# A change to a kernel

A Trainium2 kernel in Tile. Each change is traced through the code before it is run; then its result is given, and at the end why.

## The inputs

From the reference program:

~~~python
D_MODEL = 2048
BATCH = 1
SEQ = 512
DEPTH = 2
N_MIXERS = 2
N_FOX = (DEPTH + 1) // 2
N_RWKV = DEPTH // 2
FOX_HEAD_DIM = 64
FOX_HEADS = D_MODEL // FOX_HEAD_DIM
Q_BLOCK = 128
RWKV_HEAD_DIM = 64
RWKV_HEADS = D_MODEL // RWKV_HEAD_DIM
DECAY_LORA = max(32, int(round(1.8 * math.sqrt(D_MODEL) / 32)) * 32)
ICLR_LORA = max(32, int(round(1.8 * math.sqrt(D_MODEL) / 32)) * 32)
VRES_LORA = max(32, int(round(1.3 * math.sqrt(D_MODEL) / 32)) * 32)
N_SHIFT_MIX = 6
NORM_EPS = 1e-6
LNX_EPS = 64e-5
kernel_name = "fox_rwkv7_interleaved_adaln_trunk"
_drawn_inputs = setup_inputs
def setup_inputs(seed: int = 0) -> dict:
    key = jax.random.key(seed)
    ks = iter(jax.random.split(key, 40))
    D, H = D_MODEL, FOX_HEADS
    def nrm(shape, scale):
        return jax.random.normal(next(ks), shape, jnp.float32) * scale
    def uni(shape, lo, hi):
        return jax.random.uniform(next(ks), shape, jnp.float32, minval=lo, maxval=hi)
    return {
        "x": nrm((BATCH, SEQ, D), 1.0),
        "c": nrm((BATCH, D), 1.0),
        "norm_w": 1.0 + nrm((DEPTH, D), 0.02),
        "w_mod": nrm((DEPTH, D, 3 * D), D ** -0.5),
        "b_mod": nrm((DEPTH, 3 * D), 0.02),
        "fox_w_in": nrm((N_FOX, D, 4 * D + H), D ** -0.5),
        "fox_b_f": uni((N_FOX, H), 1.0, 4.0),
        "fox_q_norm_w": 1.0 + nrm((N_FOX, FOX_HEAD_DIM), 0.02),
        "fox_k_norm_w": 1.0 + nrm((N_FOX, FOX_HEAD_DIM), 0.02),
        "fox_w_out": nrm((N_FOX, D, D), D ** -0.5),
        "rwkv_mu": uni((N_RWKV, N_SHIFT_MIX, D), 0.0, 1.0),
        "rwkv_w_in": nrm((N_RWKV, 4, D, D), D ** -0.5),
        "rwkv_w0": uni((N_RWKV, D), -6.0, -1.0),
        "rwkv_w1": nrm((N_RWKV, D, DECAY_LORA), D ** -0.5),
        "rwkv_w2": nrm((N_RWKV, DECAY_LORA, D), 0.5 * DECAY_LORA ** -0.5),
        "rwkv_a0": nrm((N_RWKV, D), 0.1),
        "rwkv_a1": nrm((N_RWKV, D, ICLR_LORA), D ** -0.5),
        "rwkv_a2": nrm((N_RWKV, ICLR_LORA, D), 0.5 * ICLR_LORA ** -0.5),
        "rwkv_v0": nrm((N_RWKV, D), 0.1),
        "rwkv_v1": nrm((N_RWKV, D, VRES_LORA), D ** -0.5),
        "rwkv_v2": nrm((N_RWKV, VRES_LORA, D), 0.5 * VRES_LORA ** -0.5),
        "rwkv_k_k": 0.85 + nrm((N_RWKV, D), 0.02),
        "rwkv_k_a": 1.0 + nrm((N_RWKV, D), 0.02),
        "rwkv_r_k": nrm((N_RWKV, RWKV_HEADS, RWKV_HEAD_DIM), 0.1),
        "rwkv_lnx_w": 1.0 + nrm((N_RWKV, D), 0.02),
        "rwkv_lnx_b": nrm((N_RWKV, D), 0.02),
        "rwkv_w_out": nrm((N_RWKV, D, D), D ** -0.5),
    }
def setup_inputs(seed=0):
    import zlib
    import numpy as np
    out = dict(_drawn_inputs(seed))
    spreads = {}
    factors = {'norm_w': 3.114,
     'fox_q_norm_w': 8.0,
     'fox_k_norm_w': 8.0,
     'rwkv_a0': 3.169,
     'rwkv_v0': 2.924,
     'rwkv_lnx_w': 40.631,
     'rwkv_lnx_b': 39.123,
     'rwkv_k_k': 4.902,
     'rwkv_k_a': 2.676}
    for name, (base, spread) in spreads.items():
        noise = np.random.default_rng([zlib.crc32(name.encode()), seed]).standard_normal(out[name].shape)
        drawn = base * np.exp(spread * noise) if base else spread * noise
        out[name] = __import__('jax').numpy.asarray(drawn.astype(out[name].dtype))
    for name, factor in factors.items():
        out[name] = (out[name] * factor).astype(out[name].dtype)
    return out
~~~

## The kernel

This version passes the check below. Parts that the changes do not touch are left out, as marked.

~~~python
from contextlib import ExitStack, contextmanager
from heapq import heappop, heappush
import numpy as np
import concourse.bass as bass
import concourse.tile as tile
from concourse import mybir
from concourse.masks import make_identity
F = mybir.dt.float32
R = mybir.dt.float32r
AF = mybir.ActivationFunctionType
OP = mybir.AluOpType
AX = mybir.AxisListType
PSUM = bass.MemoryType.PSUM
DRAM = bass.MemoryType.DRAM
P = 128
T = 512
D = 2048
KT = D // P
WK = 4
H = 32
DH = 64
C = 64
NCH = T // C
LW, LA_, LV = 96, 96, 64
NS0 = 32 + 5 * P
NS1 = 6 * P
NL = LW + LA_ + LV
EDEC = float(np.exp(-0.5))
LN2 = float(np.log(2.0))
V_NW, V_BM, V_MU = 0, 2, 8
V_W0, V_A0, V_V0, V_KK, V_KA, V_RK, V_LW, V_LB = 14, 15, 16, 17, 18, 19, 20, 21
V_C = 22
NV = 23
def wtiles(w):
    n = w.shape[1] // P
    return np.ascontiguousarray(w.reshape(KT, P, n, P).transpose(2, 1, 0, 3))
def lay(x, c, norm_w, w_mod, b_mod, fox_w_in, fox_b_f, fox_q_norm_w, fox_k_norm_w,
# ... lines 38 to 61 left out
    o["qkw"] = ac(np.stack([np.tile(fox_q_norm_w[0], 2), np.tile(fox_k_norm_w[0], 2)], 1))
    o["bf"] = ac(fox_b_f.T)
    return {k: ac(v, dtype=np.float32) for k, v in o.items()}
class InOrder:
    def __init__(self, tc, engine):
        self.tc, self.engine, self.on, self.last, self.clock = tc, engine, False, None, None
    def __getattr__(self, name):
        f = getattr(self.engine, name)
        def issue(*a, **k):
            with ExitStack() as s:
                if self.on and self.last is not None:
                    s.enter_context(self.tc.issue_after(self.last.ins))
                self.last = f(*a, **k)
            if self.clock and name in ("matmul", "transpose"):
                o, n = a[0], 1
                for d in o.shape[1:]:
                    n *= d
                self.clock.t += (1 if a[2].dtype == R else 4) * n * o.shape[0] / P / 2400
            return self.last
        return issue
    @contextmanager
    def behind(self):
        on, self.on = self.on, True
        yield
        self.on = on
class Flow:
    def __init__(self):
        self.t, self.n, self.heap = 0, 0, []
    def start(self, at, task):
        self.n += 1
        heappush(self.heap, (at, self.n, task))
    def run(self):
        while self.heap and self.heap[0][0] <= self.t:
            at, _, task = heappop(self.heap)
            d = next(task, None)
            if d is not None:
                self.start(max(at, self.t - 0.8) + d, task)
    def drain(self):
        while self.heap:
            self.t = max(self.t, self.heap[0][0])
            self.run()
def body(ctx, tc, a, out, dbg=None, stop=0):
    nc = tc.nc
    pe, act, dve, pool, sp = (InOrder(tc, e) for e in (nc.tensor, nc.scalar, nc.vector,
                                                       nc.gpsimd, nc.sync))
    dbg = dbg or {}
    cp = ctx.enter_context(tc.tile_pool(name="cp", bufs=1))
    wp = ctx.enter_context(tc.tile_pool(name="wp", bufs=4))
# ... lines 110 to 112 left out
    def act_pool(name, bufs):
        ast.close()
        cur["a"] = ast.enter_context(tc.tile_pool(name=name, bufs=bufs, side="right",
                                                   reuse_waits="tile"))
    pst = ExitStack()
    ctx.callback(pst.close)
    def psum(name, **tags):
        pst.close()
        cur["p"] = pst.enter_context(tc.tile_pool(name=name, bufs=1, space=PSUM,
                                                  reuse_waits="tile"))
        cur["t"] = tags
        assert sum(tags.values()) <= 8
    dr = ctx.enter_context(tc.tile_pool(name="dr", bufs=1, space=DRAM))
    def bank(tag, bufs=None):
        return cur["p"].tile([P, T], F, tag=tag, bufs=cur["t"][tag], name=tag)
    vecs = cp.tile([P, NV, KT], F, name="vecs")
    sp.dma_start(vecs, a["vecs"])
    qkw = cp.tile([P, 2], F, name="qkw")
    bf = cp.tile([32, 1], F, name="bf")
    ident = cp.tile([P, P], F, name="ident")
    make_identity(nc, ident)
    blk = cp.tile([P, P], F, name="blk")
# ... lines 135 to 137 left out
    onesD = cp.tile([P, P], F, name="onesD")
    pool.memset(onesD, 1.0 / D)
    eps = cp.tile([P, 1], F, name="eps")
    pool.memset(eps, 1e-6)
    one = cp.tile([P, 1], F, name="one")
# ... lines 143 to 145 left out
    qwn = cp.tile([P, 1], F, name="qwn")
    pool.tensor_scalar(qwn, qkw[:, 0:1], DH ** -0.5, None, op0=OP.mult)
    bsc = cp.tile([P, 2, KT], F, name="bsc")
    for l in range(2):
        pool.tensor_scalar(bsc[:, l, :], vecs[:, V_BM + 3 * l + 1, :], 1.0, None, op0=OP.add)
    mraw = cp.tile([P, 6, 2 * KT], F, name="mraw")
    shift = cp.tile([P, 2, KT], F, name="shift")
    scale = cp.tile([P, 2, KT], F, name="scale")
    gate = cp.tile([P, 2, KT], F, name="gate")
    lneps = cp.tile([P, 1], F, name="lneps")
    pool.memset(lneps, 64e-5)
    nfloor = cp.tile([P, 1], F, name="nfloor")
    pool.memset(nfloor, -2.0 ** 26 * 1e-24 / DH)
    floor = cp.tile([P, 1], F, name="floor")
    pool.memset(floor, 2.0 ** 26 * 1e-24 / DH)
    oka = cp.tile([P, KT], F, name="oka")
    pool.tensor_scalar(oka, vecs[:, V_KA, :], -1.0, 1.0, op0=OP.mult, op1=OP.add)
    lnb = cp.tile([P, 1], F, name="lnb")
    pool.memset(lnb, 10.0 * LN2)
    center = cp.tile([P, P], F, name="center")
    pool.tensor_tensor(out=center, in0=ident, in1=blk, op=OP.subtract)
    blkr = cp.tile([P, P], R, name="blkr")
    act.activation(blkr, blk, AF.Copy)
    centerr = cp.tile([P, P], R, name="centerr")
    act.activation(centerr, center, AF.Copy)
    vfT = dr.tile([KT, P, T], F, name="vfT")
    x1d = dr.tile([KT, P, T], F, name="x1d")
    qrow = dr.tile([4, H, T], F, name="qrow")
    krow = dr.tile([4, H, T], F, name="krow")
    h1d = dr.tile([KT, P, T + 1], F, name="h1d")
    atd = dr.tile([KT, P, NCH, C], F, name="atd")
    bkd = dr.tile([KT, P, 2, NCH, C], F, name="bkd")
    qtd = dr.tile([KT, P, NCH, C], F, name="qtd")
    mld = dr.tile([4, P, 32, 32], F, name="mld")
    qld = dr.tile([4, P, 32, 32], F, name="qld")
    kTd = dr.tile([KT, P, T], F, name="kTd")
    ipd = dr.tile([KT, P, T], F, name="ipd")
    aad = dr.tile([KT, P, T], F, name="aad")
    svd = dr.tile([KT, P, T], F, name="svd")
    rTd = dr.tile([KT, P, T], F, name="rTd")
    vvd = dr.tile([KT, P, T], F, name="vvd")
    vtd = dr.tile([KT, T, P], F, name="vtd")
    ypd = dr.tile([KT, P, T], F, name="ypd")
    gd = dr.tile([KT, P, T], F, name="gd")
    mxd = dr.tile([3, KT, P, T], F, name="mxd")
    ogd = dr.tile([KT, P, T], F, name="ogd")
    zrd = dr.tile([KT, P, T], F, name="zrd")
    def act_hi(hi, src):
        act.activation(hi, src, AF.Copy)
    def split(hi, lo, src):
        act_hi(hi, src)
        dve.tensor_tensor(out=lo, in0=src, in1=hi, op=OP.subtract)
    def new_act(k):
        hi = cur["a"].tile([P, T], R, tag="hi", name="hi")
        lo = cur["a"].tile([P, T], R, tag="lo", name="lo")
        return hi, lo
    def wload(src, nk, m, tag="", pool_=None, bufs=None):
        q = pool_ or wp
        raw = q.tile([P, nk, m], F, tag="raw" + tag, name="raw", bufs=bufs or (3 if q is wp else None))
        sp.dma_start(raw, src)
        hi = q.tile([P, nk, m], R, tag="whi" + tag, name="whi", bufs=bufs)
        lo = q.tile([P, nk, m], R, tag="wlo" + tag, name="wlo", bufs=bufs)
        split(hi, lo, raw)
        return hi, lo
    def mm3(o, w, k, x, first, last, m0=0, m1=P):
        wh, wl = w
        xh, xl = x
        pe.matmul(o, wh[:, k, m0:m1], xh, start=first, stop=False)
        pe.matmul(o, wl[:, k, m0:m1], xh, start=False, stop=False)
        pe.matmul(o, wh[:, k, m0:m1], xl, start=False, stop=last)
    def proj(src, A):
        o = bank("pj")
        for h in range(0, KT, WK):
            w = wload(src[:, h:h + WK, :], WK, P)
            for k in range(WK):
                mm3(o, w, k, A[h + k], h + k == 0, h + k == KT - 1)
        return o
    mdone = set()
    def mod_unit(mp, cb, l, part, t):
        for h in range(2):
            s = slice(h * D // 2, (h + 1) * D // 2)
            w = mp.tile([P, D // 2], F, tag="wm", name="wm", bufs=3)
# ... lines 228 to 241 left out
    def silu_c(mp):
        cb = mp.tile([P, D], F, name="cb", bufs=1)
        cs = mp.tile([P, KT], F, name="cs", bufs=1)
        i = act.activation(cs, vecs[:, V_C], AF.Silu)
        return cb, cs, i
    def table(name, after):
        with tc.issue_after(after.ins):
            i = act.preload_act_table_set(name)
        return tc.issue_after(i.ins)
    def rstd_of(q, src, e, ev, tag, refine=True, bufs=None):
        r = q.tile([P, T], F, tag=tag, name=tag, bufs=bufs)
        act.activation(r, src, AF.Ln, bias=e)
        act.activation(r, r, AF.Exp, scale=-0.5)
        if refine:
            u = q.tile([P, T], F, tag=tag + "u", name=tag + "u", bufs=1)
            dve.scalar_tensor_tensor(out=u, in0=src, scalar=ev, in1=r, op0=OP.add, op1=OP.mult)
            dve.scalar_tensor_tensor(out=u, in0=u, scalar=-0.5, in1=r, op0=OP.mult, op1=OP.mult)
            dve.scalar_tensor_tensor(out=r, in0=u, scalar=1.5, in1=r, op0=OP.add, op1=OP.mult)
        return r
    def load(q, src, tag, shape=(P, T), bufs=None):
        t = q.tile(list(shape), F, tag=tag, name=tag, bufs=bufs)
        sp.dma_start(t, src)
        return t
    freed, spent = set(), set()
    PLEAD = 4
    def backbone(fl, tiles, at, ready, ends, pairs=(), lead=6):
# ... lines 268 to 282 left out
        def fetch(n):
            i, h = parts[n]
            raw = wp.tile([P, WK, P], F, tag="raw", name="raw", bufs=3)
# ... lines 286 to 289 left out
            hi = wp.tile([P, WK, P], R, tag="whi", name="whi")
            lo = wp.tile([P, WK, P], R, tag="wlo", name="wlo")
# ... lines 292 to 295 left out
        def ending(task, i):
            yield from task
            freed.add(i)
# ... lines 299 to 328 left out
    NZ = 9
    A = []
    act_pool("ap0", 16)
    psum("ps0", pj=2, ss=1, S=2, tr=2, pv=1)
    with ExitStack() as s0:
        lq = s0.enter_context(tc.tile_pool(name="lq", bufs=2, reuse_waits="tile"))
# ... lines 335 to 337 left out
        zq = zst.enter_context(tc.tile_pool(name="zs", bufs=1, side="right", reuse_waits="tile"))
        cbp = cst.enter_context(tc.tile_pool(name="cb", bufs=1, side="right", reuse_waits="tile"))
        zs = [zq.tile([P, T], F, name=f"zs{i}") for i in range(NZ)]
        with tc.tile_pool(name="st0", bufs=2, reuse_waits="tile") as q:
# ... lines 342 to 344 left out
            for k in range(KT):
                x = q.tile([P, T], F, tag=f"r{k}", name=f"x{k}", bufs=1)
# ... lines 347 to 349 left out
            for k in range(KT):
                sq = q.tile([P, T], F, tag=("sq", "sq", "xn", "zt")[k % 4], name="sq",
# ... lines 352 to 370 left out
            for k in range(KT):
# ... lines 372 to 375 left out
                xn = q.tile([P, T], F, tag="xn", name="xn")
# ... lines 377 to 386 left out
                for j in range(NZ):
# ... lines 388 to 393 left out
                    else:
                        z = q.tile([P, T], F, tag="zt", name="zt")
                        act.activation(z, o, AF.Copy)
                        pool.tensor_tensor(out=zs[j], in0=zs[j], in1=z, op=OP.add)
        fl = Flow()
# ... lines 399 to 403 left out
        q = sq0.enter_context(tc.tile_pool(name="at", bufs=2, reuse_waits="tile"))
        cmask = q.tile([P, T], F, name="cmask", bufs=1)
# ... lines 406 to 408 left out
        def until(i):
            while i is not None and i not in ends:
                yield 0.2
        def norm(j, i, o, e):
# ... lines 413 to 416 left out
            sq = q.tile([P, T], F, tag="sq", name="sq", bufs=1)
            act.activation(sq, o, AF.Square)
            yield 0.6
            h = q.tile([P, T], R, tag="sqh", name="h", bufs=1)
            l = q.tile([P, T], R, tag="sql", name="l", bufs=1)
# ... lines 422 to 429 left out
            r = q.tile([P, T], F, tag="rs", name="rs", bufs=1)
# ... lines 431 to 433 left out
            u = q.tile([P, T], F, tag="rsu", name="rsu", bufs=1)
# ... lines 435 to 438 left out
            t = q.tile([P, T], F, tag="t", name="t")
# ... lines 440 to 445 left out
        HS = (slice(0, 64), slice(64, 128))
        OFF = [0, 1, 3, 6]
        def gates(fp):
            u, e, lf = (q.tile([P, T], F, tag="Sm", name=n, bufs=3)[0:32] for n in "uel")
# ... lines 450 to 457 left out
            on, cum = (q.tile([P, T], F, tag=f"pT{i}0", name="on", bufs=1)[0:32]
# ... lines 459 to 463 left out
            for i, (sg, row, r0) in enumerate(((1.0, qrow, 2), (-1.0, krow, 0))):
                hr = q.tile([P, T], R, tag=f"k1{i}", name="cr", bufs=1)[0:32]
                pr = q.tile([P, 10 * P], F, tag="pr", name="cs")
# ... lines 467 to 476 left out
        def score(qk, pr, i):
# ... lines 478 to 480 left out
            S = bank("S")
# ... lines 482 to 484 left out
            Sm = q.tile([P, T], F, tag="Sm", name="Sm", bufs=3)
            mx = q.tile([P, 3], F, tag="mx", name="mx", bufs=6)
# ... lines 487 to 494 left out
            rc = q.tile([P, 1], F, tag="rc", name="rc", bufs=4)
            dve.reciprocal(rc, mx[:, 2:3])
            pool.tensor_scalar(pi, pi, rc, 1.0, op0=OP.mult, op1=OP.mult)
        def pair(j):
# ... lines 499 to 501 left out
            qs, ks = (q.tile([68, 2, T], R, tag=n + "2", name=n + "2", bufs=1) for n in "qk")
# ... lines 503 to 505 left out
            for h in range(2):
                s, t = HS[h], HS[1 - h]
                q1, k1 = (q.tile([P, T], R, tag=f"{n}1{h}", name=n + "1", bufs=1)
# ... lines 509 to 524 left out
            for h in range(2):
                prs.append(q.tile([P, 10 * P], F, tag="pr", name="pr"))
# ... lines 527 to 534 left out
            for h in range(2):
                ts = []
                for b in range(4):
# ... lines 538 to 543 left out
                    t = q.tile([P, m], F, tag=f"pT{h}{b}", name="pT", bufs=1)
# ... lines 545 to 559 left out
            t = lq.tile([P, T], F, tag="og", name="og")
# ... lines 561 to 564 left out
        def values(j, o, e):
            yield from until(e)
            vT = q.tile([P, T], F, tag="vT", name="vT", bufs=1)
# ... lines 568 to 574 left out
            v = q.tile([P, 4, P], F, tag="vt", name="vt")
# ... lines 576 to 578 left out
        def first():
            t = lq.tile([P, T], F, tag="z", name="k0")
            act.activation(t, st[2], AF.Copy)
            fl.start(fl.t, norm(0, 0, st[1], None))
            fl.start(fl.t + 0.4, gates(st[0]))
            yield 4
            fl.start(fl.t, norm(0, 1, t, None))
            fl.start(fl.t, values(0, st[3], None))
            yield 4
            fl.start(fl.t, norm(1, 0, st[4], None))
            yield 3
            fl.start(fl.t, norm(1, 1, st[5], None))
        def zfin(j, o, e):
            yield from until(e)
            z = q.tile([P, T], F, tag="zt", name="zt", bufs=2)
            act.activation(z, o, AF.Copy)
            yield 0.6
            pool.tensor_tensor(out=zs[j], in0=zs[j], in1=z, op=OP.add)
            yield 1.5
            sp.dma_start(zrd[j], zs[j])
        def mods(us):
            for u in us:
                fl.start(fl.t, mod_unit(q, cb, *u))
                yield MOD
        def zed(j, o, e):
            z = lq.tile([P, T], F, tag="z", name="z")
# ... lines 605 to 636 left out
        def gatings():
# ... lines 638 to 643 left out
            xp.append(s0.enter_context(tc.tile_pool(name="x1", bufs=1)))
            gz.append(gst.enter_context(tc.tile_pool(name="gz", bufs=1, reuse_waits="tile")))
# ... lines 646 to 650 left out
        def halve(k, g):
            G.append(new_act(k))
            act_hi(G[k][0], g)
            yield 0.6
            dve.tensor_tensor(out=G[k][1], in0=g, in1=G[k][0], op=OP.subtract)
            ready.add((id(G), k))
        def gathering():
            for k in range(KT - 2):
                while k not in gdone or (id(A), k) not in spent:
                    yield 0.1
                fl.start(fl.t, halve(k, gs[k]))
                yield 0.3
        def output(j, o, e):
            xr = load(lq, a["xT"][j], "z")
            yield from until(e)
            x = xp[0].tile([P, T], F, name=f"x1{j}")
# ... lines 667 to 670 left out
            if j == 0:
                act.preload_act_table_set("natural_log_exp_and_others")
                acc.append(xp[0].tile([P, T], F, name="acc"))
                act.activation(acc[0], x, AF.Square)
            else:
                sq = lq.tile([P, T], F, tag="og", name="sq")
# ... lines 677 to 683 left out
        free = {"g0": 4}
        gs = {}
# ... lines 686 to 688 left out
        pe.clock = fl
# ... lines 690 to 692 left out
        fl.start(0, mods([(0, 2, t) for t in range(KT)] + [(1, 1, t) for t in range(KT)] +
                         [(1, 0, t) for t in range(KT)] + [(1, 2, t) for t in range(KT)]))
# ... lines 695 to 702 left out
        at = {}
# ... lines 704 to 721 left out
        A = []
        ks = [bank(t) for t in ("pj", "pj", "x", "x", "S", "S")]
        with tc.tile_pool(name="st1", bufs=2, reuse_waits="tile") as q:
            for k in range(KT):
                xp = q.tile([P, T + 1], F, tag="xn", name="xn")
# ... lines 727 to 731 left out
                hp = q.tile([P, T + 1], F, tag="hp", name="hp")
# ... lines 733 to 737 left out
                d = q.tile([P, T], F, tag="d", name="d")
                dve.tensor_tensor(out=d, in0=xp[:, 0:T], in1=xn, op=OP.subtract)
                m = q.tile([P, T], F, tag="m", name="m")
# ... lines 741 to 743 left out
                for i, n in ((1, 0), (2, 5)):
                    m = q.tile([P, T], F, tag=f"m{n}", name="m")
# ... lines 746 to 750 left out
    def col(v, j):
        return vecs[:, v, j:j + 1]
    def c3(t):
        return t.rearrange("p (c t) -> p c t", c=NCH)
    fl = Flow()
    NK = KT - len(ks)
    mq = ctx.enter_context(tc.tile_pool(name="mq", bufs=2, reuse_waits="tile"))
    pools = ExitStack()
    ctx.callback(pools.close)
    q = pools.enter_context(tc.tile_pool(name="kq", bufs=2, reuse_waits="tile"))
# ... lines 761 to 764 left out
    ends, ups, vd, qd, rd, yd, zd = (set() for _ in range(7))
    def until(i):
        while i not in ends:
            yield 0.2
    NHP = 5
    free = {"m": NHP, "eN": 1, "bk": 1, "B": 1, "gab": 12, "qt": 5, "half": 4, "prk": 2, "sv": 1, "vf": 2}
    rings = {"S": {}, "x": {}}
    def need(tag):
        r = rings[tag]
        while len(r) > 1 and r[len(r) - 2] > fl.t:
            yield 0.2
        r[len(r)] = 1e9
        return len(r) - 1
    def read(tag, n):
        rings[tag][n] = fl.t + 0.7
    def means(q, w, x, th, tl):
        hi = q.tile([P, T], R, tag=th, name="mhi")
        lo = q.tile([P, T], R, tag=tl, name="mlo")
        act_hi(hi, x)
        yield 0.6
        dve.tensor_tensor(out=lo, in0=x, in1=hi, op=OP.subtract)
        yield 1.8
        n = yield from need("S")
        ss = bank("S")
        pe.matmul(ss, w, hi, start=True, stop=False)
        pe.matmul(ss, w, lo, start=False, stop=True)
        return ss, n
    def take(tag):
        while not free[tag]:
            yield 0.2
        free[tag] -= 1
    def mixed(i, to, old, k, m):
        while len(to) < k or k and (id(old), k - 1) not in spent:
            yield 0.1
        to.append(new_act(k))
        act_hi(to[k][0], m)
        yield 0.5
        e = pool if (k + 1) % (2, 2, 99)[i] == 0 else dve
        e.tensor_tensor(out=to[k][1], in0=m, in1=to[k][0], op=OP.subtract)
        ready.add((id(to), k))
        free["m"] += 1
    def mixing(i, to, old):
        for k in range(KT):
            while (i, k) not in premixed:
                yield 0.2
            yield from take("m")
            fl.start(fl.t + 2, mixed(i, to, old, k, load(mq, mxd[i, k], "hp", bufs=NHP)))
            yield 0.1
    premixed = {(i, k) for i in (1, 2) for k in range(KT)}
    def keep(j, o):
        t = mq.tile([P, T], F, tag="z", name="kt")
        act.activation(t, o, AF.Copy)
        yield 1.5
        sp.dma_start(kTd[j], t)
    lspan = ((0, LW), (LW, LW + LA_), (LW + LA_, NL))
    lb, la = [], []
    def lora_k(q, k):
# ... lines 822 to 826 left out
        wh = q.tile([P, 1, NL], R, tag="whl", name="whl")
        wl = q.tile([P, 1, NL], R, tag="wll", name="wll")
        act_hi(wh[:, 0], raw)
        ns = (1, 4, 3)
        ms = [q.tile([P, T], F, tag=f"m{n}", name="m", bufs=1 + (n == 3)) for n in ns]
        d = q.tile([P, T], F, tag="d", name="d")
        pool.tensor_tensor(out=d, in0=hp[:, 0:T], in1=hp[:, 1:], op=OP.subtract)
        ts = [tuple(q.tile([P, T], R, tag=f"m{x}{n}", name="m" + x) for x in "hl") for n in ns]
# ... lines 835 to 857 left out
    def lora_act(q):
        for o, (m0, m1), fn, nm in zip(lb, lspan, (AF.Tanh, AF.Copy), "wa"):
            t = q.tile([m1 - m0, T], F, tag="t", name="t", bufs=1)
            act.activation(t, o[0:m1 - m0], fn)
            h = q.tile([m1 - m0, T], R, tag=nm + "h", name=nm + "h", bufs=1)
            l = q.tile([m1 - m0, T], R, tag=nm + "l", name=nm + "l", bufs=1)
            split(h, l, t)
            la.append((h, l))
        t = q.tile([2 * LV, T], F, tag="t", name="t", bufs=1)
        o = lb[2][0:LV]
        for i in range(2):
            act.activation(t[i * LV:i * LV + LV], o, AF.Copy)
        h = q.tile([2 * LV, T], R, tag="vh", name="vh", bufs=1)
        l = q.tile([LV, T], R, tag="vl", name="vl", bufs=1)
        act_hi(h, t)
        dve.tensor_tensor(out=l, in0=t[0:LV], in1=h[0:LV], op=OP.subtract)
        la.append((h, l))
    uw = {}
    def lora_w(q, g, n):
        nm, rows = (("w2", LW), ("a2", LA_), ("v2", LV))[n]
        raw = load(q, a[nm][:, g * T:(g + 1) * T], "w2r", (rows, T), bufs=3)
        if n == 2:
            wh = q.tile([2 * LV, T], R, tag="v2h", name="v2h", bufs=2)
        else:
            wh = q.tile([rows, T], R, tag="w2h", name="w2h", bufs=4)
            wl = q.tile([rows, T], R, tag="w2l", name="w2l", bufs=4)
        yield 6.5
        act_hi(wh[0:rows], raw)
        yield 1.2
        if n == 2:
            dve.tensor_tensor(out=wh[LV:], in0=raw, in1=wh[0:LV], op=OP.subtract)
        else:
            dve.tensor_tensor(out=wl, in0=raw, in1=wh, op=OP.subtract)
        yield 1.2
        uw[g, n] = (wh,) if n == 2 else (wh, wl)
    def lora_up(q, j, n):
# ... lines 894 to 903 left out
        t = q.tile([P, T], F, tag="sig", name="sig", bufs=6)
        yield 0.7
        i = act.activation(t, o, AF.Sigmoid, bias=col(v, j))
        if n == 0:
            yield 0.8
            ip = q.tile([P, T], F, tag="ip", name="ip", bufs=3)
# ... lines 910 to 917 left out
    def values(j, o, e):
# ... lines 919 to 923 left out
        sv = load(vq, svd[j], "sv", bufs=1)
# ... lines 925 to 935 left out
        tr = bank("S")
# ... lines 937 to 939 left out
        vt = vq.tile([P, 4, P], F, tag="vt", name="vt", bufs=1)
# ... lines 941 to 947 left out
    gabs, eIs, qts = {}, [], []
    def keys(q, j):
# ... lines 950 to 953 left out
        sq = q.tile([P, T], F, tag="sq", name="sq")
        act.activation(sq, kt, AF.Square, scale=col(V_KK, j))
        eI = eIs[0]
        act.activation(eI[:, :, 1:], c3(ip), AF.Exp, scale=-EDEC)
        yield 2.2
        ss, n = yield from means(q, blkr, sq, "mh", "ml")
        yield 0.7
        t = q.tile([P, T], F, tag="t", name="t")
# ... lines 962 to 966 left out
        eN = q.tile([P, NCH, C], F, tag="eN", name="eN")
        act.activation(eN, c3(ip), AF.Exp, scale=EDEC)
        yield 2
        kk = q.tile([P, NCH, C], F, tag="kk", name="kk")
        dve.scalar_tensor_tensor(out=kk, in0=c3(kt), scalar=col(V_KK, j), in1=c3(t),
                                 op0=OP.mult, op1=OP.mult)
        at = q.tile([P, NCH, C], F, tag="at", name="at", bufs=2)
        yield 0.7
        dve.scalar_tensor_tensor(out=at, in0=kk, scalar=-1.0, in1=eI[:, :, 0:C],
                                 op0=OP.mult, op1=OP.mult)
        yield 0.7
        yield from take("bk")
        bk = q.tile([P, 2, NCH, C], F, tag="bk", name="bk")
        dve.tensor_tensor(out=kk, in0=kk, in1=c3(aa), op=OP.mult)
# ... lines 981 to 992 left out
        yield 1.5
        yield from take("gab")
        gab = q.tile([P, 2, 4, C], F, tag="gab", name="gab", bufs=12)
        for h in range(2):
            s = slice(64 * h, 64 * h + 64)
            n = yield from need("S")
            g = bank("S")
            for c in range(4):
                pe.matmul(g[:, c * P:(c + 1) * P],
                          bk[s, 0, 2 * c:2 * c + 2].rearrange("p c t -> p (c t)"),
                          at[s, 2 * c:2 * c + 2].rearrange("p c t -> p (c t)"),
                          start=True, stop=True)
            yield 0.7
            g3 = g.rearrange("p (c t) -> p c t", c=4)
            act.activation(gab[0:64, h], g3[0:64, :, 0:C], AF.Copy)
            act.activation(gab[64:128, h], g3[64:128, :, C:P], AF.Copy)
            read("S", n)
            yield 0.7
        gabs[j] = gab
        free["bk"] += 1
        yield 1.5
        for p in range(2):
# ... lines 1015 to 1021 left out
        if j % 4 == 3:
            fl.start(fl.t + 1, invert(q, j // 4))
            for i in range(4):
                fl.start(fl.t + (DINV + 8 if j // 4 in DG else INV) + 5 * i,
                         inverse(q, j - 3 + i))
    def invert(q, grp):
        yield 3
        while not md >= set(range(4 * grp, 4 * grp + 4)):
            yield 0.2
        m = q.tile([P, 32, 32], F, tag="lane", name="lane", bufs=2)
        sp.dma_start(m, mld[grp])
        for s in range(1, 31):
            n = 31 - s
            t = q.tile([P, s, n], F, tag="lt", name="lt")
            e = dve if grp in DG else pool
            e.tensor_tensor(out=t, in0=m[:, 0:s, s:s + 1].broadcast_to([P, s, n]),
                               in1=m[:, s:s + 1, s + 1:].broadcast_to([P, s, n]),
                               op=OP.mult)
            e.tensor_tensor(out=m[:, 0:s, s + 1:], in0=m[:, 0:s, s + 1:], in1=t,
                            op=OP.add)
            if grp in DG:
                yield DINV / 30
        pool.affine_select(out=m, in_=m, pattern=[[-1, 32], [1, 32]],
                           compare_op=OP.is_ge, fill=0.0, base=-1, channel_multiplier=0)
        pool.memset(m.rearrange("p s t -> p (s t)")[:, 0:1024:33], 1.0)
        pool.dma_start(qld[grp], m)
    def inverse(q, j):
        yield from take("qt")
        gab = gabs.pop(j)
        qt = qts[j % 5]
        ga = gab.rearrange("p h c t -> p (h c) t")
        RS = (slice(0, 32), slice(32, 64)), (slice(64, 96), slice(96, 128))
        for p in range(2):
            for b in range(2):
                l = 32 * (j % 4) + 16 * p + 8 * b
                sp.dma_start(qt[RS[p][b], :, 32 * b:32 * b + 32],
                             qld[j // 4, l:l + 8].rearrange("c s t -> s c t"))
        yield 9
        t11 = q.tile([P, NCH, 32], F, tag="t11", name="t11", bufs=2)
        for top, low in RS:
            dve.transpose(t11[top], qt[top, :, 0:32])
            yield 0.5
        yield 2
        us = q.tile([P, NCH, 32], F, tag="us", name="us", bufs=2)
        n = yield from need("x")
        u = bank("x")
        for p, (top, low) in enumerate(RS):
            for c in range(NCH):
                pe.matmul(u[low, c * 32:c * 32 + 32], ga[top, c, 32:64], t11[top, c, :],
                          start=True, stop=True, tile_position=(64 * p, 64 * p + 32))
        yield 1
        for top, low in RS:
            act.activation(us[low], u[low, 0:256].rearrange("p (c t) -> p c t", c=NCH),
                           AF.Copy)
            yield 0.6
        read("x", n)
        free["gab"] += 1
        yield 2
        n = yield from need("x")
        x = bank("x")
        for p, (top, low) in enumerate(RS):
            for c in range(NCH):
                pe.matmul(x[top, c * 32:c * 32 + 32], us[low, c, :], qt[low, c, 32:64],
                          start=True, stop=True, tile_position=(64 * p + 32, 64 * p))
        yield 1
        for top, low in RS:
            act.activation(qt[top, :, 32:64], x[top, 0:256].rearrange(
                "p (c t) -> p c t", c=NCH), AF.Copy)
            yield 0.6
        read("x", n)
        yield 1.5
        sp.dma_start(qtd[j], qt)
        qd.add(j)
        free["qt"] += 1
    HS = (slice(0, 64), slice(64, 128))
    OS = (slice(64, 128), slice(0, 64))
    QP, GP, staged = [], [], {}
    HC = NCH // 2
    def stage(q, j):
        eI = q.tile([P, NCH, C + 1], F, tag="eI", name="eI", bufs=2)
        rt = load(q, rTd[j], "rt", bufs=2)
        bk = q.tile([P, NCH, 2, C], F, tag="bk", name="bk", bufs=2)
# ... lines 1104 to 1108 left out
        dec = q.tile([P, NCH], F, tag="dec", name="dec", bufs=3)
        yield from take("prk")
        prk = q.tile([P, NCH, C], F, tag="prk", name="prk", bufs=2)
        sp.dma_start(prk, ipd[j].rearrange("p (c t) -> p c t", c=NCH))
        rv = c3(rt)
        for cc in range(2):
            yield from take("half")
            cs = slice(HC * cc, HC * cc + HC)
            L, SV = ([q.tile([P, HC] + w, F, tag=f"{n}{h}", name=f"{n}{h}", bufs=4)
# ... lines 1118 to 1136 left out
    def stage_half(q, j, cc, L, SV, qp, gp, bk, eI, rv, dec, prk):
# ... lines 1138 to 1144 left out
        for h in range(2):
# ... lines 1146 to 1149 left out
            dve.scalar_tensor_tensor(out=prk[s, cs], in0=L[h][s, :, 1, :],
                                     scalar=vecs[s, V_RK, j:j + 1],
                                     in1=bk[s, cs, 1 - h, :], op0=OP.mult, op1=OP.mult)
            yield 0.6
        yield 0.7
        for h in range(2):
            s, t = HS[h], OS[h]
            n = yield from need("S")
            g = bank("S")
            for c in range(HC):
                pe.matmul(g[:, c * P:(c + 1) * P],
                          bk[s, HC * cc + c].rearrange("p a t -> p (a t)"),
                          L[h][s, c].rearrange("p a t -> p (a t)"), start=True, stop=True)
            yield 0.7
            g3 = g.rearrange("p (c n) -> p c n", c=HC)
            act.activation(L[h][t].rearrange("p c a t -> p c (a t)"), g3[t], AF.Copy)
            act.activation(gp[h][s], g3[s, :, C:], AF.Copy)
            read("S", n)
            pool.affine_select(out=L[h][t], in_=L[h][t], pattern=[[0, HC], [1, 2], [1, C]],
                               compare_op=OP.is_ge, fill=0.0, base=-1,
                               channel_multiplier=-1)
# ... lines 1171 to 1178 left out
        tok = []
        for h in range(2):
            s = HS[h]
            n = yield from need("S")
            tr = bank("S")
            for c in range(HC):
                pe.transpose(tr[:, c * C:(c + 1) * C],
                             bk[s, HC * cc + c].rearrange("p a t -> p (a t)"), ident[s, s])
            yield 0.5
            t = q.tile([P, HC, C], F, tag=f"tok{h}", name="tok", bufs=4)
            act.activation(t.rearrange("p c t -> p (c t)"), tr[:, 0:HC * C], AF.Copy)
            read("S", n)
            tok.append(t)
        staged[j, cc] = L, SV, qp, gp, dec, tok
        if cc == 0:
            return
        vv = load(q, vvd[j], "vv", bufs=1)
# ... lines 1196 to 1199 left out
        bv = q.tile([P, T], F, tag="bv", name="bv", bufs=2)
# ... lines 1201 to 1206 left out
    def hop():
        n = fl.t // HOP
        while fl.t // HOP == n:
            yield 0.1
    def chain(q, j):
        active.add(j)
        y = bank("y")
        for c in range(NCH):
# ... lines 1215 to 1227 left out
            xs = q.tile([P, C], F, tag="xs", name="xs", bufs=4)
# ... lines 1229 to 1243 left out
            if not last:
                for h in range(2):
                    pe.matmul(x[HS[h], 2 * C:3 * C], tok[h][:, i, :], SV[h][:, i, :],
                              start=True, stop=True, skip_group_check=True)
                for h in range(2):
                    s = HS[h]
# ... lines 1250 to 1259 left out
        ys = q.tile([P, T], F, tag="ys", name="ys")
# ... lines 1261 to 1263 left out
        while j not in staged:
# ... lines 1265 to 1268 left out
        dc = q.tile([P, T], F, tag="ys", name="dc")
        sq = q.tile([P, T], F, tag="sq", name="sq", bufs=2)
# ... lines 1271 to 1291 left out
    def recept(j, o, e):
        yield from until(e)
        t = mq.tile([P, T], F, tag="z", name="r")
        act.activation(t, o, AF.Copy)
        yield 1.5
        sp.dma_start(rTd[j], t)
        rd.add(j)
    def gated(j, o, e):
        yield from until(e)
        z = mq.tile([P, T], F, tag="z", name="z")
# ... lines 1302 to 1304 left out
        while j not in yd:
# ... lines 1306 to 1318 left out
    def halve(k, g):
        G.append(new_act(k))
        act_hi(G[k][0], g)
        yield 0.6
        dve.tensor_tensor(out=G[k][1], in0=g, in1=G[k][0], op=OP.subtract)
        ready.add((id(G), k))
    def gated_act(k, g):
        while len(G) < k or k and (id(Az), k - 1) not in spent:
            yield 0.1
        yield from halve(k, g)
        free["m"] += 1
    def gathering():
        for k in range(KT - 2):
            while k not in zd:
                yield 0.2
            yield from take("m")
            fl.start(fl.t + 2.5, gated_act(k, load(mq, gd[k], "hp", bufs=NHP)))
            yield 0.1
    def output(j, o, e):
        yield from take("m")
        x = load(mq, x1d[j], "hp", bufs=NHP)
        yield from until(e)
        dve.scalar_tensor_tensor(out=x, in0=o, scalar=gate[:, 1, j:j + 1], in1=x,
                                 op0=OP.mult, op1=OP.add)
        sp.dma_start(out[j], x)
        free["m"] += 1
    def kept(j, o, e):
        yield from until(e)
        yield from keep(j, o)
    STW = 5
    DG, DINV = (3,), 25
    HOP = 2.15
    INV, KEY = 50, 9.8
    def side(q):
# ... lines 1353 to 1361 left out
        q = pools.enter_context(tc.tile_pool(name="uq", bufs=2, reuse_waits="tile"))
        for n in range(3):
            fl.start(fl.t, lora_w(q, 0, n))
        rmask = q.tile([P, NCH, C], F, name="rmask", bufs=1)
# ... lines 1366 to 1380 left out
        kp = pools.enter_context(tc.tile_pool(name="kp", bufs=1, reuse_waits="tile"))
        eIs.append(kp.tile([P, NCH, C + 1], F, name="eI"))
        for i in range(5):
            qts.append(kp.tile([P, NCH, C], F, name=f"qt{i}"))
# ... lines 1385 to 1396 left out
        rk = pools.enter_context(tc.tile_pool(name="rk", bufs=1, reuse_waits="tile"))
        vqs.append(rk)
        for i in range(4):
            QP.append([rk.tile([P, HC, C], F, name=f"QP{i}{h}") for h in range(2)])
            GP.append([rk.tile([P, HC, C], F, name=f"GP{i}{h}") for h in range(2)])
# ... lines 1402 to 1404 left out
        def stages():
            for j in range(KT):
                while j not in rd:
                    yield 0.2
                yield from stage(rk, j)
# ... lines 1410 to 1425 left out
    at = {}
# ... lines 1427 to 1433 left out
    pe.clock = fl
# ... lines 1435 to 1441 left out
def build(nc, arrays, dbg=(), stop=0):
    a = {k: nc.dram_tensor("in_" + k, v.shape, mybir.dt.from_np(v.dtype),
                           kind="ExternalInput").ap() for k, v in arrays.items()}
    out = nc.dram_tensor("out_0_dram", (KT, P, T), F, kind="ExternalOutput").ap()
    d = {k: nc.dram_tensor("dbg_" + k, s, F, kind="ExternalOutput").ap() for k, s in dbg}
    with tile.TileContext(nc) as tc, ExitStack() as ctx:
        body(ctx, tc, a, out, d, stop)
    return out
def kernel(**inputs):
    import concourse.bacc as bacc
    from concourse.bass_utils import run_bass_kernel_spmd
    arrays = lay(**{k: np.asarray(v) for k, v in inputs.items()})
    nc = bacc.Bacc("TRN2", target_bir_lowering=False, num_devices=1)
    build(nc, arrays)
    r = run_bass_kernel_spmd(nc, [{"in_" + k: v for k, v in arrays.items()}], core_ids=[0])
    o = r.results[0]["out_0_dram"]
    return np.ascontiguousarray(o.reshape(D, T).T)[None]
~~~

## The check

Each version is built for the chip and then run in the instruction-level simulator with its race detector on. The run must end, and the outputs must be finite and agree with the reference within bounds. A version can fail by a data race, a semaphore race, a deadlock, NaN or inf, wrong values, a read of memory that it has not written, or a refusal by the build. The simulator fills memory that was never written with NaN and refuses most reads of bytes that still belong to an earlier tile. Tile gives a tile its slot at its first write; tiles of one tag take their slots in the order in which the code first writes them, while other ready work may be reordered; a deadlock over slots is found when the kernel is built. The race detector takes semaphore waits and drains, with what follows from them, as order. Queue order serves between TensorE's matmuls and transposes, except in the row-tile case below; on another engine it does not order a compute instruction's write after an earlier compute instruction's read, whatever the distance. It also counts as data races, when nothing orders them, two engines on one PSUM bank and 32-partition quadrant, reads included; two matmuls from different row tiles of one tiling mode into one bank and quadrant; and two Pool instructions in which different Q7 cores both read or both write the same 16 partitions, the cores being counted from each operand's start partition. A wait on an engine's compute instruction covers its earlier compute instructions. Most reads of SBUF or PSUM bytes last written under another tensor's name are refused, padding included.

## Change 1, to the kernel above

~~~diff
--- before.py
+++ after.py
@@ -76,7 +76,8 @@
                 o, n = a[0], 1
                 for d in o.shape[1:]:
                     n *= d
-                self.clock.t += (1 if a[2].dtype == R else 4) * n * o.shape[0] / P / 2400
+                w = o.shape[0] if a[1].shape[0] > 64 else o.shape[0] * a[1].shape[0] / P
+                self.clock.t += (1 if a[2].dtype == R else 4) * n * w / P / 2400
             return self.last
         return issue
     @contextmanager
@@ -767,7 +768,7 @@
         while i not in ends:
             yield 0.2
     NHP = 5
-    free = {"m": NHP, "eN": 1, "bk": 1, "B": 1, "gab": 12, "qt": 5, "half": 4, "prk": 2, "sv": 1, "vf": 2}
+    free = {"m": NHP, "eI": 1, "eN": 1, "bk": 1, "B": 1, "gab": 12, "qt": 5, "half": 4, "prk": 2, "sv": 1, "vf": 2}
     rings = {"S": {}, "x": {}}
     def need(tag):
         r = rings[tag]
@@ -775,6 +776,13 @@
             yield 0.2
         r[len(r)] = 1e9
         return len(r) - 1
+    def need2(tag):
+        r = rings[tag]
+        while any(r[i] > fl.t for i in range(max(0, len(r) - 2), len(r))):
+            yield 0.1
+        n = len(r)
+        r[n] = r[n + 1] = 1e9
+        return n, n + 1
     def read(tag, n):
         rings[tag][n] = fl.t + 0.7
     def means(q, w, x, th, tl):
@@ -868,9 +876,10 @@
         for i in range(2):
             act.activation(t[i * LV:i * LV + LV], o, AF.Copy)
         h = q.tile([2 * LV, T], R, tag="vh", name="vh", bufs=1)
-        l = q.tile([LV, T], R, tag="vl", name="vl", bufs=1)
+        l = q.tile([2 * LV, T], R, tag="vl", name="vl", bufs=1)
+        pool.memset(l[LV:].bitcast(F), 0.0)
         act_hi(h, t)
-        dve.tensor_tensor(out=l, in0=t[0:LV], in1=h[0:LV], op=OP.subtract)
+        dve.tensor_tensor(out=l[0:LV], in0=t[0:LV], in1=h[0:LV], op=OP.subtract)
         la.append((h, l))
     uw = {}
     def lora_w(q, g, n):
@@ -953,6 +962,7 @@
         yield 5
         sq = q.tile([P, T], F, tag="sq", name="sq")
         act.activation(sq, kt, AF.Square, scale=col(V_KK, j))
+        yield from take("eI")
         eI = eIs[0]
         act.activation(eI[:, :, 1:], c3(ip), AF.Exp, scale=-EDEC)
         yield 2.2
@@ -974,6 +984,7 @@
         yield 0.7
         dve.scalar_tensor_tensor(out=at, in0=kk, scalar=-1.0, in1=eI[:, :, 0:C],
                                  op0=OP.mult, op1=OP.mult)
+        free["eI"] += 1
         yield 0.7
         yield from take("bk")
         bk = q.tile([P, 2, NCH, C], F, tag="bk", name="bk")
@@ -993,20 +1004,20 @@
         yield 1.5
         yield from take("gab")
         gab = q.tile([P, 2, 4, C], F, tag="gab", name="gab", bufs=12)
+        ns = yield from need2("S")
+        gs = [bank("S") for _ in ns]
+        for c in range(4):
+            for h in range(2):
+                pe.matmul(gs[h][:, c * P:(c + 1) * P],
+                          bk[HS[h], 0, 2 * c:2 * c + 2].rearrange("p c t -> p (c t)"),
+                          at[HS[h], 2 * c:2 * c + 2].rearrange("p c t -> p (c t)"),
+                          start=True, stop=True)
+        yield 0.7
         for h in range(2):
-            s = slice(64 * h, 64 * h + 64)
-            n = yield from need("S")
-            g = bank("S")
-            for c in range(4):
-                pe.matmul(g[:, c * P:(c + 1) * P],
-                          bk[s, 0, 2 * c:2 * c + 2].rearrange("p c t -> p (c t)"),
-                          at[s, 2 * c:2 * c + 2].rearrange("p c t -> p (c t)"),
-                          start=True, stop=True)
-            yield 0.7
-            g3 = g.rearrange("p (c t) -> p c t", c=4)
+            g3 = gs[h].rearrange("p (c t) -> p c t", c=4)
             act.activation(gab[0:64, h], g3[0:64, :, 0:C], AF.Copy)
             act.activation(gab[64:128, h], g3[64:128, :, C:P], AF.Copy)
-            read("S", n)
+            read("S", ns[h])
             yield 0.7
         gabs[j] = gab
         free["bk"] += 1
@@ -1021,9 +1032,9 @@
         md.add(j)
         if j % 4 == 3:
             fl.start(fl.t + 1, invert(q, j // 4))
-            for i in range(4):
-                fl.start(fl.t + (DINV + 8 if j // 4 in DG else INV) + 5 * i,
-                         inverse(q, j - 3 + i))
+            for i in range(0, 4, 2):
+                fl.start(fl.t + (DINV + 8 if j // 4 in DG else INV) + 6 * i,
+                         inverse(q, (j - 3 + i, j - 2 + i)))
     def invert(q, grp):
         yield 3
         while not md >= set(range(4 * grp, 4 * grp + 4)):
@@ -1045,54 +1056,66 @@
                            compare_op=OP.is_ge, fill=0.0, base=-1, channel_multiplier=0)
         pool.memset(m.rearrange("p s t -> p (s t)")[:, 0:1024:33], 1.0)
         pool.dma_start(qld[grp], m)
-    def inverse(q, j):
-        yield from take("qt")
-        gab = gabs.pop(j)
-        qt = qts[j % 5]
-        ga = gab.rearrange("p h c t -> p (h c) t")
+    def inverse(q, js):
         RS = (slice(0, 32), slice(32, 64)), (slice(64, 96), slice(96, 128))
-        for p in range(2):
-            for b in range(2):
-                l = 32 * (j % 4) + 16 * p + 8 * b
-                sp.dma_start(qt[RS[p][b], :, 32 * b:32 * b + 32],
-                             qld[j // 4, l:l + 8].rearrange("c s t -> s c t"))
+        gas, qs, t11s, uss = [], [], [], []
+        for j in js:
+            yield from take("qt")
+            qt = qts[j % 5]
+            gas.append(gabs.pop(j).rearrange("p h c t -> p (h c) t"))
+            qs.append(qt)
+            for p in range(2):
+                for b in range(2):
+                    l = 32 * (j % 4) + 16 * p + 8 * b
+                    sp.dma_start(qt[RS[p][b], :, 32 * b:32 * b + 32],
+                                 qld[j // 4, l:l + 8].rearrange("c s t -> s c t"))
         yield 9
-        t11 = q.tile([P, NCH, 32], F, tag="t11", name="t11", bufs=2)
-        for top, low in RS:
-            dve.transpose(t11[top], qt[top, :, 0:32])
-            yield 0.5
-        yield 2
-        us = q.tile([P, NCH, 32], F, tag="us", name="us", bufs=2)
+        for qt in qs:
+            t11 = q.tile([P, NCH, 32], F, tag="t11", name="t11", bufs=2)
+            t11s.append(t11)
+            for top, low in RS:
+                dve.transpose(t11[top], qt[top, :, 0:32])
+                yield 0.5
+        yield 1.5
         n = yield from need("x")
         u = bank("x")
-        for p, (top, low) in enumerate(RS):
+        for i in range(2):
             for c in range(NCH):
-                pe.matmul(u[low, c * 32:c * 32 + 32], ga[top, c, 32:64], t11[top, c, :],
-                          start=True, stop=True, tile_position=(64 * p, 64 * p + 32))
+                for p, (top, low) in enumerate(RS):
+                    pe.matmul(u[low, i * 256 + c * 32:i * 256 + c * 32 + 32],
+                              gas[i][top, c, 32:64], t11s[i][top, c, :],
+                              start=True, stop=True, tile_position=(64 * p, 64 * p + 32))
         yield 1
-        for top, low in RS:
-            act.activation(us[low], u[low, 0:256].rearrange("p (c t) -> p c t", c=NCH),
-                           AF.Copy)
-            yield 0.6
+        for i in range(2):
+            us = q.tile([P, NCH, 32], F, tag="us", name="us", bufs=2)
+            uss.append(us)
+            for top, low in RS:
+                act.activation(us[low], u[low, i * 256:i * 256 + 256].rearrange(
+                    "p (c t) -> p c t", c=NCH), AF.Copy)
+                yield 0.5
         read("x", n)
-        free["gab"] += 1
-        yield 2
+        free["gab"] += 2
+        yield 1.5
         n = yield from need("x")
         x = bank("x")
-        for p, (top, low) in enumerate(RS):
+        for i in range(2):
             for c in range(NCH):
-                pe.matmul(x[top, c * 32:c * 32 + 32], us[low, c, :], qt[low, c, 32:64],
-                          start=True, stop=True, tile_position=(64 * p + 32, 64 * p))
+                for p, (top, low) in enumerate(RS):
+                    pe.matmul(x[top, i * 256 + c * 32:i * 256 + c * 32 + 32],
+                              uss[i][low, c, :], qs[i][low, c, 32:64],
+                              start=True, stop=True, tile_position=(64 * p + 32, 64 * p))
         yield 1
-        for top, low in RS:
-            act.activation(qt[top, :, 32:64], x[top, 0:256].rearrange(
-                "p (c t) -> p c t", c=NCH), AF.Copy)
-            yield 0.6
+        for i in range(2):
+            for top, low in RS:
+                act.activation(qs[i][top, :, 32:64], x[top, i * 256:i * 256 + 256].rearrange(
+                    "p (c t) -> p c t", c=NCH), AF.Copy)
+                yield 0.5
         read("x", n)
         yield 1.5
-        sp.dma_start(qtd[j], qt)
-        qd.add(j)
-        free["qt"] += 1
+        for i in range(2):
+            sp.dma_start(qtd[js[i]], qs[i])
+            qd.add(js[i])
+            free["qt"] += 1
     HS = (slice(0, 64), slice(64, 128))
     OS = (slice(64, 128), slice(0, 64))
     QP, GP, staged = [], [], {}
@@ -1152,19 +1175,21 @@
                                      in1=bk[s, cs, 1 - h, :], op0=OP.mult, op1=OP.mult)
             yield 0.6
         yield 0.7
+        ns = yield from need2("S")
+        gs = [bank("S") for _ in ns]
+        for c in range(HC):
+            for h in range(2):
+                s = HS[h]
+                pe.matmul(gs[h][:, c * P:(c + 1) * P],
+                          bk[s, HC * cc + c].rearrange("p a t -> p (a t)"),
+                          L[h][s, c].rearrange("p a t -> p (a t)"), start=True, stop=True)
+        yield 0.7
         for h in range(2):
             s, t = HS[h], OS[h]
-            n = yield from need("S")
-            g = bank("S")
-            for c in range(HC):
-                pe.matmul(g[:, c * P:(c + 1) * P],
-                          bk[s, HC * cc + c].rearrange("p a t -> p (a t)"),
-                          L[h][s, c].rearrange("p a t -> p (a t)"), start=True, stop=True)
-            yield 0.7
-            g3 = g.rearrange("p (c n) -> p c n", c=HC)
+            g3 = gs[h].rearrange("p (c n) -> p c n", c=HC)
             act.activation(L[h][t].rearrange("p c a t -> p c (a t)"), g3[t], AF.Copy)
             act.activation(gp[h][s], g3[s, :, C:], AF.Copy)
-            read("S", n)
+            read("S", ns[h])
             pool.affine_select(out=L[h][t], in_=L[h][t], pattern=[[0, HC], [1, 2], [1, C]],
                                compare_op=OP.is_ge, fill=0.0, base=-1,
                                channel_multiplier=-1)
@@ -1176,19 +1201,15 @@
                            in1=eI[:, cs, C:C + 1].unsqueeze(2).broadcast_to([P, HC, 2, C]),
                            op=OP.mult)
         yield 4
-        tok = []
-        for h in range(2):
-            s = HS[h]
-            n = yield from need("S")
-            tr = bank("S")
-            for c in range(HC):
-                pe.transpose(tr[:, c * C:(c + 1) * C],
-                             bk[s, HC * cc + c].rearrange("p a t -> p (a t)"), ident[s, s])
-            yield 0.5
-            t = q.tile([P, HC, C], F, tag=f"tok{h}", name="tok", bufs=4)
-            act.activation(t.rearrange("p c t -> p (c t)"), tr[:, 0:HC * C], AF.Copy)
-            read("S", n)
-            tok.append(t)
+        n = yield from need("S")
+        tr = bank("S")
+        for c in range(HC):
+            pe.transpose(tr[:, c * P:(c + 1) * P],
+                         bk[:, HC * cc + c].rearrange("p a t -> p (a t)"), ident)
+        yield 0.5
+        tok = q.tile([P, HC, 2, C], F, tag="tok", name="tok", bufs=4)
+        act.activation(tok.rearrange("p c h t -> p (c h t)"), tr, AF.Copy)
+        read("S", n)
         staged[j, cc] = L, SV, qp, gp, dec, tok
         if cc == 0:
             return
@@ -1243,7 +1264,7 @@
             yield from hop()
             if not last:
                 for h in range(2):
-                    pe.matmul(x[HS[h], 2 * C:3 * C], tok[h][:, i, :], SV[h][:, i, :],
+                    pe.matmul(x[HS[h], 2 * C:3 * C], tok[:, i, h, :], SV[h][:, i, :],
                               start=True, stop=True, skip_group_check=True)
                 for h in range(2):
                     s = HS[h]
~~~

### Trace

1. The hunks in order.
 - `InOrder.issue`: the clock weight now depends on `a[1].shape[0]`, with no device access.
 - `free` gains `"eI": 1`; `need2` claims two entries of a ring.
 - `lora_act`: `l` (tag `vl`) grows from 64 to 128 partitions; rows 64-127 are zeroed on Pool through `bitcast(F)`, and rows 0-63 are written by DVE.
 - `keys`: `take("eI")` comes before `eIs[0]` is written, and the release comes after `at`; the `gab` matmuls use two `S` banks, alternating h.
 - `invert` launch and `inverse`: j runs in pairs; tags `t11` and `us`, banks `x` (512 columns), `qts`, `qld`, `qtd`.
 - `stage_half`: the `g` matmuls use two `S` banks, alternating h; one full 128x128 transpose per c; `tok` becomes one tile `[P, HC, 2, C]`.
 - `chain`: `tok[:, i, h, :]` becomes the stationary operand.

2. Clock. Does every call have a usable `a[1]`? `matmul(o, lhsT, rhs, ...)` and `transpose(o, in, ident)` pass it positionally in every printed call. For K = 64 and M = 128, w = 64; for K = 32 and M = 32, w = 8. Only emission times change, and these values are finite and positive.

3. `need2`. With an empty ring, `range(0, 0)` gives `any` = False, so n = 0 and r[0] = r[1] = 1e9. With length 6 it looks at r[4] and r[5], the last two owners, which are the only ones that can hold two slots. `need` looks at r[len-2], so after a `need2` it waits for the pair's first read, as it should. `read("S", ns[h])` replaces 1e9 for both entries. Could a task wait here for ever? Other claimers can pass it while one bank stays busy, but they are finite tasks that release after their read, so the wait ends. No holder of an `S` entry waits for another one in the printed code: `keys` gets both at once, and `stage_half` reads both before its next `need("S")`.

4. `eI`. `eIs[0]` is one tile. Holding order: `eI`, then `S` through `means`, then probably `eN` (lines 962-966 are left out), then `eI` is released, then `bk`, then `gab`. A task waiting for `eI` has taken nothing earlier in the printed lines. A holder of `bk` or `gab` has already released `eI`. No ring of waits forms. Would a later use of `eI` in the hidden lines 981-992 be harmed? The old code had no token there at all, so the new one only narrows overlap, and Tile still tracks the emitted accesses.

5. `vl`. Rows 64-127: the memset on Pool covers partitions 64 to 127; rows 0-63 come from DVE, so all 128 are written before any reader. The two writers touch disjoint partitions. `h[0:LV]` and `t[0:LV]` both start at partition 0, so the two SBUF inputs share a quadrant. Growth is nil per partition, since 64-row tiles reserve their bytes anyway. Does the consumer fit? `lora_up` is partly left out and was not edited: if it slices `wh` by `l`'s row count, K = 128 with zeros adds nothing; if it fixes `wh[0:LV]` against all of `l`, shapes would disagree. The zero padding only makes sense for the first form. `wh` itself has all `2 * LV` rows written in `lora_w` (ACT 0-63, DVE 64-127), so zeros do not meet unwritten bytes. Whether the builder objects to a float32 memset feeding an fp32r operand is not shown; zero is exact in either.

6. `keys` matmuls. At c = 0, h = 0 reads partitions 0-63 and writes `gs[0]` columns 0-127; h = 1 reads 64-127 and writes `gs[1]`. The row tiles differ and run together, so could they share a bank and quadrant? `gs` holds two live tiles, each 2 KiB, one bank each. At c = 3, columns 384-511 end the bank. The Trainium skill's PSUM page makes the hazard per bank and quadrant, and these are different banks. `start=True` on each clears bits over its bank, but no partial sum is accumulated across instructions, so nothing is lost. ACT then reads both halves of each bank and `gab` is fully filled as before.

7. `inverse` resources. Pair (0,1) takes qt slots 0,1; (2,3) takes 2,3; free becomes 1. Pair (4,5) takes slot 4 for j = 4, and j = 5 uses slot 0, waiting for the release that (0,1) makes together only if that has not come yet. Last group: (12,13) uses slots 2,3 and (14,15) uses 4,0; their previous owners are (7,8), (9,10), with the owners in earlier pairs completing first when pairs finish in order. Pairs start 12 apart and reach `u` about 12.5 after start, so order holds. Hold and wait: one pair can hold one slot while waiting, but older pairs already own both of theirs and go on to release. `gab` is freed by 2 for two popped tiles, matching.

8. `inverse` matmuls. For i = 0, c = 0: p = 0 reads rows 0-31, writes partitions 32-63, position (0, 32); p = 1 reads rows 64-95, writes 96-127, position (64, 96). Both hit one bank but different quadrants. For i = 1, c = 7: columns 480-511, inside the bank. Each quadrant is written by one row tile only. The second product has positions (32, 0) and (96, 64), quadrants 0 and 2, again separate. ACT reads only the written quadrants (`low` for `u`, `top` for `x`). No unwritten part is touched.

9. `t11` and `us` with 2 buffers: a pair uses both. The next pair's `t11` waits for this pair's `u` matmuls, which depend on this pair's transposes and an `x` bank, not on the next pair. `us` waits likewise for the previous `x` matmuls. A cycle would need a queue-ordering edge as well, which `InOrder`'s `issue_after` can give; likely none closes one here, since a pair reaches its `u` matmuls about 12.5 after its start and the next pair first writes `t11` about 21 after it.

10. `stage_half`. `gs[h]` follows step 6. `L[h][t]` is written by ACT after the matmuls that read `L[h][s]`, with `t` the opposite half; all inputs come from before. The transpose: `bk[:, idx]` is [128, 128], and output column 64h + t holds partition 64h + t, so `tr[:, c*128 + 64h + t]` is what the old `tok[h][:, c, t]` held. Four blocks fill 512 columns exactly; the `p (c h t)` copy matches. `tok[:, i, h, :]` is [128, 64], as the old operand. Bytes: 4 x 2048 now against 2 x 4 x 1024 before, equal. Both halves of `bk` were read before, so nothing unwritten appears.

11. Weighing. No printed access shows a fault. The riskiest new access is the pair of concurrent row tiles in `keys` and `stage_half`, closed by `gs = [bank("S") for _ in ns]`, separate banks, and in `inverse` by `tile_position` with distinct output quadrants. What remains is the hidden `lora_up` shape and a builder rule on the bitcast memset, followed by a slot stall from the new emission order. The forecast is a pass.

Verdict before the run: it passes the check (chance of passing: 75 in 100).

### Result

The version passed the check.

## Why change 1 passed

A near version produced NaN or inf:

~~~text
NonfiniteError: lt_16426 has 15 nonfinite elements, 0.09014423076923077%
~~~

From that version to this one:

~~~diff
--- before.py
+++ after.py
@@ -769,5 +769,5 @@
             yield 0.2
     NHP = 5
-    free = {"m": NHP, "eN": 1, "bk": 1, "B": 1, "gab": 12, "qt": 5, "half": 4, "prk": 2, "sv": 1, "vf": 2}
+    free = {"m": NHP, "eI": 1, "eN": 1, "bk": 1, "B": 1, "gab": 12, "qt": 5, "half": 4, "prk": 2, "sv": 1, "vf": 2}
     rings = {"S": {}, "x": {}}
     def need(tag):
@@ -963,4 +963,5 @@
         sq = q.tile([P, T], F, tag="sq", name="sq")
         act.activation(sq, kt, AF.Square, scale=col(V_KK, j))
+        yield from take("eI")
         eI = eIs[0]
         act.activation(eI[:, :, 1:], c3(ip), AF.Exp, scale=-EDEC)
@@ -984,4 +985,5 @@
         dve.scalar_tensor_tensor(out=at, in0=kk, scalar=-1.0, in1=eI[:, :, 0:C],
                                  op0=OP.mult, op1=OP.mult)
+        free["eI"] += 1
         yield 0.7
         yield from take("bk")
~~~

`eIs[0]` is one SBUF tile shared by all `keys` tasks. A task fills it with `act.activation(eI[:, :, 1:], c3(ip), AF.Exp, scale=-EDEC)`, then yields several times, also in `means` at `need("S")`, before `at` reads `eI[:, :, 0:C]`. Tile orders conflicting accesses as the code emits them. If a second task emits its fill inside that gap, the first task's `at` is correctly synchronised but reads the other head pair's decays. `take("eI")` before the fill and `free["eI"] += 1` after the read keep a second fill out.

The near version differs only by those lines and the `"eI": 1` entry. Its message names `lt_16426`, the product tile of `invert`: 15 elements at 0.0901% means 16640 = 128 × 130, so s × n is 5 × 26 or 26 × 5. Likely mismatched decays in `at`, set against `eN`'s growing exponentials in `bk`, made entries that overflowed as `invert` multiplied them; the message does not name that pair.

The kernel before the change had no token. There, likely, only emission timing kept fills apart: 8.0 of printed yields lie between fill and read, against `KEY = 9.8`, whose use is not printed. `need2` claims two entries of the `S` ring and can lengthen the wait at `need("S")`. The rule comes from the code.

On a chip. No chip run of this version is shown, and a pass in the simulator leaves that open.

The trace in hindsight. The forecast was right, but for reasons that miss the main risk. Step 4 examined the token for deadlock and for harm to uses in left-out lines, not for the fault that it prevents. Its words "so the new one only narrows overlap" are true but stop short: the overlap that the token removes is the one in which one task's fill replaces decays another has yet to read. "Tile still tracks the emitted accesses" is true but gives no protection, since the emission order itself would be wrong. Step 11 weighs only new accesses, and so leaves out `eI`, an old access whose spacing the change can alter. Steps 6, 8 and 10 recount correctly. The pass settles step 5's doubt about `lora_up`, which rested on left-out lines, and the bitcast memset, and step 11's slot stall, for this run.

To carry over. When a change adds yields or shared-bank waits to coroutine-emitted code, check for every single shared tile that no other task can emit its overwrite between a task's fill and its last read: Tile preserves the emitted order of conflicting accesses, not the intended one.
